# A change to a kernel

A Trainium2 kernel in Tile for eight cores. Each change is traced through the code before it is run; then its result is given, and at the end why.

## The inputs

From the reference program:

~~~python
D_MODEL = 2048
BATCH = 1
SEQ = 256
DEPTH = 1
CHUNK = 64
N_META = 16
D_MIX = D_MODEL
D_POOL = D_MIX // 2
POOL_WINDOWS = (2, 4, 8, 16)
N_POOL_GROUPS = len(POOL_WINDOWS)
POOL_GROUP = D_POOL // N_POOL_GROUPS
D_ATT = D_MIX - D_POOL
HEAD_DIM = 128
N_HEADS = D_ATT // HEAD_DIM
D_IN = D_POOL + 3 * D_ATT + N_HEADS
D_FF = ((8 * D_MODEL // 3 + 255) // 256) * 256
Q_BLOCK = 128
EPS = 1e-6
kernel_name = "hymba_pool_fox_macaron_block"
_drawn_inputs = setup_float32
def setup_float32(seed: int = 0) -> dict:
    key = jax.random.key(0)
    ks = jax.random.split(key, 20)
    f32 = jnp.float32
    def nrm(k, shape, s):
        return jax.random.normal(k, shape, f32) * s
    def gain(k, shape):
        return 1.0 + 0.05 * jax.random.normal(k, shape, f32)
    return {
        "x": jax.random.normal(ks[0], (BATCH, SEQ, D_MODEL), f32),
        "meta_tokens": nrm(ks[1], (N_META, D_MODEL), 1.0),
        "ffn1_norm": gain(ks[2], (DEPTH, D_MODEL)),
        "ffn1_w_gate": nrm(ks[3], (DEPTH, D_MODEL, D_FF), D_MODEL ** -0.5),
        "ffn1_w_up": nrm(ks[4], (DEPTH, D_MODEL, D_FF), D_MODEL ** -0.5),
        "ffn1_w_down": nrm(ks[5], (DEPTH, D_FF, D_MODEL), D_FF ** -0.5),
        "mix_norm": gain(ks[6], (DEPTH, D_MODEL)),
        "w_in": nrm(ks[7], (DEPTH, D_MODEL, D_IN), D_MODEL ** -0.5),
        "b_forget": jax.random.uniform(ks[8], (DEPTH, N_HEADS), f32, minval=1.0, maxval=5.0),
        "q_norm": gain(ks[9], (DEPTH, HEAD_DIM)),
        "k_norm": gain(ks[10], (DEPTH, HEAD_DIM)),
        "pool_w": nrm(ks[11], (DEPTH, N_POOL_GROUPS, POOL_GROUP, POOL_GROUP), POOL_GROUP ** -0.5),
        "pool_scale": 1.0 + 0.1 * jax.random.normal(ks[12], (DEPTH, D_POOL), f32),
        "w_out": nrm(ks[13], (DEPTH, D_MIX, D_MODEL), D_MIX ** -0.5),
        "ffn2_norm": gain(ks[14], (DEPTH, D_MODEL)),
        "ffn2_w_gate": nrm(ks[15], (DEPTH, D_MODEL, D_FF), D_MODEL ** -0.5),
        "ffn2_w_up": nrm(ks[16], (DEPTH, D_MODEL, D_FF), D_MODEL ** -0.5),
        "ffn2_w_down": nrm(ks[17], (DEPTH, D_FF, D_MODEL), D_FF ** -0.5),
    }
def setup_float32(seed=0):
    import zlib
    import numpy as np
    out = dict(_drawn_inputs(seed))
    spreads = {}
    factors = {'q_norm': 6.121, 'k_norm': 6.045, 'ffn2_norm': 3.357}
    for name, (base, spread) in spreads.items():
        noise = np.random.default_rng([zlib.crc32(name.encode()), seed]).standard_normal(out[name].shape)
        drawn = base * np.exp(spread * noise) if base else spread * noise
        out[name] = __import__('jax').numpy.asarray(drawn.astype(out[name].dtype))
    for name, factor in factors.items():
        out[name] = (out[name] * factor).astype(out[name].dtype)
    return out
def setup_inputs():
    return {k: jnp.asarray(v).astype(jnp.bfloat16) for k, v in setup_float32(0).items()}
~~~

## The kernel

This version passes the check below.

~~~python
import ml_dtypes
import numpy as np
import concourse.bass as bass
import concourse.tile as tile
from concourse import masks, mybir
from concourse.kernels.custom_comms.operand import get_peer_info
from concourse.libnrt import PhysicalAddress, logical_to_physical_core_id
BF = mybir.dt.bfloat16
F32 = mybir.dt.float32
F32R = mybir.dt.float32r
AF = mybir.ActivationFunctionType
OP = mybir.AluOpType
ET = mybir.EngineType
CORES = ("core_a", "core_b", "hbm")
GROUPS = [list(range(8))]
D = 2048
T = 272
NM = 16
S = 256
FF = 704
EPS = 1e-6
BIG = 1e30
KT = 16
HO = (0, 144)
HW = (144, 128)
LN_EXP = "natural_log_exp_and_others"
SILU = "silu_and_others"
def input_shard_spec():
    return {
        "ffn1_w_gate": (None, None, CORES),
        "ffn1_w_up": (None, None, CORES),
        "ffn1_w_down": (None, CORES, None),
        "ffn2_w_gate": (None, None, CORES),
        "ffn2_w_up": (None, None, CORES),
        "ffn2_w_down": (None, None, CORES),
        "w_out": (None, None, CORES),
        "pool_w": (None, ("core_a", "core_b"), None, "hbm"),
        "pool_scale": (None, CORES),
    }
def _tables():
    bf = ml_dtypes.bfloat16
    q = np.arange(128)[:, None]
    k = np.arange(T)[None, :]
    mask = np.zeros((128, 144 + T), np.float32)
    mask[:, 0:144] = np.where(k <= NM + q, 0.0, BIG)[:, 0:144]
    mask[:, 144:] = np.where(k <= 144 + q, 0.0, BIG)
    full = np.zeros((8, T, S), np.float32)
    sel = np.zeros((8, 72, 384), np.float32)
    for core in range(8):
        w = (2, 4, 8, 16)[core // 2]
        for j in range(S):
            t = j + NM
            full[core, t - w + 1 : t + 1, j] += 1.0 / w
            full[core, t, j] -= 1.0
        for r in range(8):
            sel[core, r * 9 + 8, 0:128] = 1.0
            sel[core, r * 9 + core, 128:256] = 1.0
            sel[core, r * 9 + 8, 256:384] = 128.0 * EPS / D
    band = np.zeros((8, 128, 4, 128), np.float32)
    band[:, :, 0] = full[:, 0:128, 0:128]
    band[:, 0:16, 1] = full[:, 128:144, 0:128]
    band[:, 0:16, 2] = full[:, 128:144, 128:256]
    band[:, :, 3] = full[:, 144:272, 128:256]
    return mask.astype(bf), band.astype(bf), sel
def kernel(tc, ins, outs):
    nc = tc.nc
    with tc.manual_schedule(engines={ET.PE, ET.Activation, ET.DVE, ET.SP}):
        _body(tc, nc, ins, outs[0])
def _body(tc, nc, ins, out):
    pe, dve, act, pool, sp = nc.tensor, nc.vector, nc.scalar, nc.gpsimd, nc.sync
    pid = sp.partition_id()
    pidp = pool.partition_id()
    pidd = dve.partition_id()
    mask, band, sel = _tables()
    d_mask = nc.inline_tensor(mask, name="mask_tab")
    d_band = nc.inline_tensor(band, name="band_tab")
    d_sel = nc.inline_tensor(sel, name="sel_tab")
    SYNC = mybir.DependencyInfo(mybir.DependencyClass.Sync, mybir.DependencyReason.DATA)
    last = []
    def wload(o, i, after=None, depth=3, q=None):
        x = (q or sp).dma_start(out=o, in_=i)
        if depth and len(last) >= depth:
            tc.add_manual_dep(x.ins, last[-depth].ins.name, SYNC, reason="pace")
        if after is not None:
            tc.add_manual_dep(x.ins, after.ins.name, SYNC, reason="turn")
        last.append(x)
    def sload(o, i):
        x = pool.dma_start(out=o, in_=i)
        tc.add_manual_dep(x.ins, last[12].ins.name, SYNC, reason="turn")
    with (
        tc.sbuf_pool(name="sb", bufs=1) as sb,
        tc.sbuf_pool(name="wk", bufs=2) as wk,
        tc.psum_pool(name="ps", bufs=6) as ps,
        tc.psum_pool(name="pt", bufs=2) as pt,
    ):
        xrow = sb.tile([128, 2, D], BF, name="xrow", tag="late")
        xmeta = sb.tile([16, D], BF, name="xmeta", tag="lateh")
        nrm = sb.tile([16, 128], BF, name="nrm")
        xv = ins["x"][0].rearrange("(b p) d -> p b d", p=128)
        def load_x(c, q=None):
            cs = slice(c * 512, c * 512 + 512)
            wload(xrow[:, :, cs], xv[:, :, cs], depth=0, q=q)
        load_x(0, act)
        wload(xmeta[:], ins["meta_tokens"][:, :], depth=0, q=act)
        wload(nrm[:], ins["ffn1_norm"][0].rearrange("(k p) -> k p", p=128), depth=0, q=act)
        act.preload_act_table_set(LN_EXP)
        hidr = sb.tile([128, 40 * S], BF, name="hidr")
        warm = hidr[:, 0:512]
        dve.memset(warm, 0.0)
        ident = sb.tile([128, 128], BF, name="ident")
        masks.make_identity(nc, ident[:])
        ident = ident[:]
        ones = sb.tile([128, 128], BF, name="ones")
        dve.memset(ones[:], 1.0)
        onesf = sb.tile([128, 128], F32R, name="onesf")
        dve.memset(onesf[:].bitcast(F32), 1.0)
        epst = sb.tile([128, 1], F32, name="epst")
        dve.memset(epst[:], EPS)
        eps2 = sb.tile([128, 1], F32, name="eps2")
        dve.memset(eps2[:], EPS * EPS)
        ssq = sb.tile([128, 15], F32, name="ssq")
        dve.memset(ssq[:], 0.0)
        wf = sb.tile([128, 2, 128], BF, name="wf")
        dve.memset(wf[:], 0.0)
        sq1 = sb.tile([128, 128], BF, name="sq1")
        dve.memset(sq1[:], 0.0)
        dve.memset(sq1[:, 8:9], 1.0)
        gu = {}
        def gu_tiles(n):
            gu[n] = [sb.tile([128, 4, 2 * FF], BF, name=f"{n}_gu{c}", tag=f"wgu{c}") for c in range(4)]
            g = ins[n + "_w_gate"][0].rearrange("(k p) f -> p k f", p=128)
            u = ins[n + "_w_up"][0].rearrange("(k p) f -> p k f", p=128)
            return g, u
        g1_, u1_ = gu_tiles("ffn1")
        for c in range(4):
            for kk in (slice(0, 2), slice(2, 4)):
                kd = slice(c * 4 + kk.start, c * 4 + kk.stop)
                wload(gu["ffn1"][c][:, kk, 320:FF], g1_[:, kd, 320:FF], depth=0)
                wload(gu["ffn1"][c][:, kk, FF + 320 :], u1_[:, kd, 320:FF], depth=0)
            if c < 3:
                load_x(c + 1)
        for c in range(4):
            kd = slice(c * 4, c * 4 + 4)
            wload(gu["ffn1"][c][:, :, FF : FF + 320], u1_[:, kd, 0:320], depth=0)
        for c in range(2):
            kd = slice(c * 4, c * 4 + 4)
            wload(gu["ffn1"][c][:, :, 0:320], g1_[:, kd, 0:320], depth=0)
        xsl = sb.tile([128, 2, 256], BF, name="xsl")
        xslm = sb.tile([16, 256], BF, name="xslm")
        sload(xsl[:], ins["x"][0, :, bass.ds(pidp * 256, 256)].rearrange("(b p) d -> p b d", p=128))
        sload(xslm[:], ins["meta_tokens"][:, bass.ds(pidp * 256, 256)])
        sload(wf[:, :, 0:8], ins["w_in"][0, bass.ds(pidp * 256, 256), 4096:4104].rearrange("(m p) f -> p m f", p=128))
        for c in range(2, 4):
            kd = slice(c * 4, c * 4 + 4)
            wload(gu["ffn1"][c][:, :, 0:320], g1_[:, kd, 0:320], depth=0)
        rows = sb.tile([16, 128], BF, name="rows")
        dve.memset(rows[:], 0.0)
        sload(rows[0:2, :], ins["mix_norm"][0, bass.ds(pidp * 256, 256)].rearrange("(m p) -> m p", p=128))
        sload(rows[2:4, :], ins["ffn2_norm"][0, bass.ds(pidp * 256, 256)].rearrange("(m p) -> m p", p=128))
        sload(rows[4:5, :], ins["q_norm"][:, :])
        sload(rows[5:6, :], ins["k_norm"][:, :])
        sload(rows[6:7, :], ins["pool_scale"][:, :])
        wd1 = sb.tile([128, 5, D], BF, name="wd1", tag="wd1")
        wd1h = sb.tile([128, 1280], BF, name="wd1h", tag="wd1h")
        wd1v = ins["ffn1_w_down"][0]
        wload(wd1h[0:64, 0:768], wd1v[640:704, 0:768], depth=0)
        wload(wd1h[64:128, 0:768], wd1v[640:704, 768:1536], depth=0)
        wload(wd1h[0:64, 768:1280], wd1v[640:704, 1536:2048], depth=0)
        for j in (3, 4, 0, 1, 2):
            wload(wd1[:, j], wd1v[j * 128 : j * 128 + 128], depth=0)
        def dn_tiles(n, tag):
            return (
                sb.tile([128, 5, 8, 256], BF, name=tag, tag=tag),
                sb.tile([128, 4, 256], BF, name=tag + "h", tag=tag + "h"),
            )
        def load_dn(n, tiles):
            w = ins[n + "_w_down"][0].rearrange("(r f) c -> f r c", r=8)
            for j in range(5):
                wload(tiles[0][:, j], w[j * 128 : j * 128 + 128])
            wload(tiles[1][0:64], w[640:704, 0:4])
            wload(tiles[1][64:128], w[640:704, 4:8])
        bfr = sb.tile([1, 1], BF, name="bfr")
        sload(bfr[:], ins["b_forget"][:, bass.ds(pidp, 1)])
        selt = sb.tile([72, 384], F32R, name="selt")
        sload(selt[:], d_sel[bass.ds(pidp, 1), :, :].rearrange("o p t -> p (o t)"))
        maskt = sb.tile([128, 144 + T], BF, name="maskt")
        sload(maskt[:], d_mask[:, :])
        bandt = sb.tile([128, 4, 128], BF, name="bandt")
        sload(bandt[:], d_band[bass.ds(pidp, 1), :, :, :].rearrange("o p b t -> p (o b) t"))
        def warmup(n):
            for _ in range(n):
                p = ps.tile([128, 512], F32, name="pwarm", tag="acc")
                pe.matmul(p[:], warm[:, 0:128], warm, start=True, stop=True)
        warmup(6)
        gT = sb.tile([128, 16], F32, name="gT")
        p0 = pt.tile([128, 16], BF, name="p0", tag="t")
        pe.transpose(p0[:], nrm[:], ident[0:16, 0:16])
        dve.tensor_copy(gT[:], p0[:])
        xT = sb.tile([128, KT, T], BF, name="xT", tag="xT")
        p0 = pt.tile([128, KT, 16], BF, name="pmeta", tag="t")
        for k in range(KT):
            pe.transpose(p0[:, k, :], xmeta[:, k * 128 : k * 128 + 128], ident[0:16, 0:16])
        dve.tensor_tensor(xT[:, :, 0:16], p0[:], gT[:].unsqueeze(2).to_broadcast([128, KT, 16]), op=OP.mult)
        def trans_chunk(c, fill=0):
            for k in range(c * 4, c * 4 + 4):
                trans(k, fill)
        def trans(k, fill=0):
            if True:
                ks = slice(k * 128, k * 128 + 128)
                p = pt.tile([128, S], BF, name="ptx", tag="t")
                pe.transpose(p[:, 0:128], xrow[:, 0, ks], ident)
                pe.transpose(p[:, 128:256], xrow[:, 1, ks], ident)
                warmup(fill)
                if k % 2 == 0 or k > 4 and k % 4 == 3:
                    dve.tensor_scalar(xT[:, k, 16:], p[:], gT[:, k : k + 1], None, op0=OP.mult)
                else:
                    act.activation(xT[:, k, 16:], p[:], AF.Copy, scale=gT[:, k : k + 1])
        def gcol(i):
            return 640 if i < 0 else i * 128
        def ucol(i):
            return 768 + i * 128
        colA = [gcol(3), gcol(4), ucol(2), ucol(3), ucol(4)]
        accA = []
        def mm_chunk(c, ks=range(4)):
            for k in (c * 4 + i for i in ks):
                for i, col in enumerate(colA):
                    pe.matmul(accA[i][:], gu["ffn1"][c][:, k - c * 4, col : col + 128], xT[:, k, :], start=k == 0, stop=k == KT - 1)
        junk = sb.tile([128, D], BF, name="junk", tag="wo")
        def xsq(b, q):
            cs = slice(q * 512, q * 512 + 512)
            i = 7 + b * 4 + q
            act.activation(junk[:, cs], xrow[:, b, cs], AF.Square, accum_out=ssq[:, i : i + 1])
        junk2 = sb.tile([16, D], BF, name="junk2", tag="pw")
        def msq(q):
            cs = slice(q * 512, q * 512 + 512)
            dve.scalar_tensor_tensor(junk2[:, cs], xmeta[:, cs], 1.0, xmeta[:, cs], op0=OP.mult, op1=OP.mult, accum_out=ssq[0:16, 3 + q : 4 + q])
        trans(0, 1)
        trans(1)
        trans(2)
        accA += [ps.tile([128, T], F32, name=f"accA{i}", tag="acc") for i in range(5)]
        sq_at = {0: ((0, 0),), 1: ((1, 0),), 2: ((0, 1),), 3: ((1, 1),), 5: ((0, 2),), 6: ((1, 2),), 8: ((0, 3),), 9: ((1, 3),)}
        for k in range(14):
            mm_chunk(k // 4, (k % 4,))
            if k < 13:
                trans(k + 3)
            for b, q in sq_at.get(k, ()):
                xsq(b, q)
            if k in (1, 3, 5, 7):
                msq(k // 2)
        dve.tensor_reduce(ssq[:, 0:3], ssq[:, 3:15].rearrange("p (b q) -> p b q", q=4), axis=mybir.AxisListType.X, op=OP.add)
        act.activation(ssq[:, 0:3], ssq[:, 0:3], AF.Ln, scale=1.0 / D, bias=epst[:, 0:1])
        act.activation(ssq[:, 0:3], ssq[:, 0:3], AF.Exp, scale=-0.5)
        act.preload_act_table_set(SILU)
        mm_chunk(3, range(2, 4))
        rb1 = sb.tile([128, T], F32, name="rb1")
        prb = pt.tile([128, T], F32, name="prb", tag="t")
        for col, n_, idx in ((0, 16, 0), (16, 128, 1), (144, 128, 2)):
            dg = wk.tile([128, 128], F32R, name="dg", tag=("z", "rr", "sc")[idx], bufs=1)
            dve.tensor_scalar(dg[:, 0:n_], ident[:, 0:n_], ssq[:, idx : idx + 1], None, op0=OP.mult)
            pe.matmul(prb[:, col : col + n_], onesf[:], dg[:, 0:n_], start=True, stop=True)
        dve.tensor_copy(rb1[:], prb[:])
        lo, hi = slice(0, 64), slice(64, 128)
        def proj(n, col, rhs, W, ks=range(KT), p=None):
            if p is None:
                p = ps.tile([128, W], F32, name="pgu", tag="acc")
            for k in ks:
                pe.matmul(p[:], gu[n][k // 4][:, k % 4, col : col + 128], rhs(k), start=k == ks_first, stop=k == ks_last)
            return p
        ks_first, ks_last = 0, KT - 1
        def sw(cc, dst, src, sem):
            inc = cc.remote_dma_broadcast_einops(dst, src, remote_sem=sem, repeat="R p f -> S p R f")
            cc.wait_inc(sem, inc, acquire=[dst])
            return cc.last_trigger
        def ranks(arm):
            rank, node = arm.logical % 8, arm.node_id_4
            return rank, lambda r: PhysicalAddress.from_phys(logical_to_physical_core_id(arm.logical - rank + r, node), node_id=node)
        def gather0(cc, dst, src, sem):
            for arm in tc.SwitchCoreId([ET.Pool], n=128):
                rank, core = ranks(arm)
                to = core(0)
                masks_ = [get_peer_info(core(r), to).peer_dma_mask for r in range(8)]
                cc.remote_dma(dst[:, rank], src, remote_sem=sem, pid=to.pnc, routing_id=to.rid, dma_engine_mask=masks_[rank])
                if rank == 0:
                    cc.wait_inc(sem, sum(m.bit_count() for m in masks_), acquire=[dst])
        hid = hidr[:].rearrange("p (j r t) -> p j r t", j=5, r=8)
        def xchg(side, h, m):
            o = side * 4352 + (m * 1152 if h == 0 else 2304 + m * 1024)
            return hidr[:, o : o + 8 * HW[h]].rearrange("p (r t) -> p r t", r=8)
        hgA = sb.tile([128, 2, 8, 144], BF, name="hgA")
        hgB = sb.tile([128, 2, 8, 128], BF, name="hgB")
        hgh = (hgA, hgB)
        stA = sb.tile([72, 144], F32R, name="stA")
        stB = sb.tile([72, 128], F32R, name="stB")
        sth = (stA, stB)
        class Glu:
            def __init__(self, cc, rb, W, off, sems, nm):
                self.cc, self.rb, self.W, self.off, self.sems, self.nm = cc, rb, W, off, sems, nm
                self.g = {}
                self.u = {}
                self.inc = 0
            def _u(self, i):
                if i not in self.u:
                    self.u[i] = wk.tile([128, self.W], BF, name=f"u{self.nm}", tag="u", bufs=7)
                return self.u[i]
            def gate(self, i, p):
                self.g[i] = wk.tile([128, self.W], BF, name=f"g{self.nm}", tag="g", bufs=4)
                dve.tensor_tensor(self.g[i][:], p[:], self.rb[:], op=OP.mult)
            def up(self, i, p):
                dve.tensor_tensor(self._u(i)[hi], p[lo], self.rb[lo], op=OP.mult)
                dve.tensor_tensor(self._u(i + 1)[lo], p[hi], self.rb[hi], op=OP.mult)
            def mixed(self, p):
                self.g[5] = wk.tile([128, self.W], BF, name=f"gh{self.nm}", tag="gh", bufs=2)
                dve.tensor_tensor(self.g[5][lo], p[lo], self.rb[lo], op=OP.mult)
                dve.tensor_tensor(self._u(0)[lo], p[hi], self.rb[hi], op=OP.mult)
            def make(self, i, o):
                n_ = 128 if i < 5 else 64
                s1 = wk.tile([128, self.W], BF, name="s1", tag="s1")
                act.activation(s1[0:n_], self.g[i][0:n_], AF.Silu)
                dve.tensor_tensor(o[0:n_], s1[0:n_], self.u[i][0:n_], op=OP.mult)
            def send(self, i):
                n_ = 128 if i < 5 else 64
                hm = wk.tile([128, self.W], BF, name="hm", tag="hm", bufs=3)
                self.make(i, hm)
                cs = slice(self.off, self.off + self.W)
                dst = hid[:, i, :, cs] if i < 5 else hidh[0:64, :, cs]
                self.inc += self.cc.remote_dma_broadcast_einops(dst, hm[0:n_], remote_sem=self.sems, repeat="R p f -> S p R f")
            def arrive(self):
                cs = slice(self.off, self.off + self.W)
                self.cc.wait_inc(self.sems, self.inc, acquire=[hid[:, :, :, cs], hidh[0:64, :, cs]])
                dve.tensor_copy(hidh[hi, 0:4, cs], hidh[lo, 4:8, cs])
        h0T = sb.tile([128, 2, T], BF, name="h0T")
        hgain = sb.tile([128, 2, T], F32, name="hgain")
        h1T = sb.tile([128, 2, T], F32, name="h1T")
        hgs = sb.tile([128, 2, T], BF, name="hgs")
        sqs = sb.tile([128, 2, T], BF, name="sqs")
        gc = sb.tile([128, 16], F32, name="gc")
        gqk = sb.tile([128, 1], F32, name="gqk")
        bcol = sb.tile([128, 1], F32, name="bcol")
        nbcol = sb.tile([128, 1], F32, name="nbcol")
        wi = sb.tile([128, 4, KT, 128], BF, name="wi", tag="late")
        wid = ins["w_in"][0].rearrange("(r m p) f -> p m r f", m=2, p=128)
        hm1 = sb.tile([128, 6, T], BF, name="hm1")
        with tc.collective(replica_groups=GROUPS, shared_outs=[hidr[:], hgA[:], hgB[:], stA[:], stB[:], wi[:]], sems=16) as cc:
            sems = cc.sems
            x1 = lambda k: xT[:, k, :]
            G = Glu(cc, rb1, T, 0, None, "1")
            G.gate(3, accA[0])
            G.up(2, accA[2])
            G.gate(4, accA[1])
            G.up(3, accA[3])
            G.make(3, hm1[:, 3, :])
            G.up(4, accA[4])
            G.make(4, hm1[:, 4, :])
            G.mixed(proj("ffn1", gcol(-1), x1, T))
            G.make(5, hm1[:, 5, :])
            dve.tensor_copy(hm1[hi, 5, :], hm1[lo, 5, :])
            G.up(0, proj("ffn1", ucol(0), x1, T))
            G.gate(0, proj("ffn1", gcol(0), x1, T))
            G.make(0, hm1[:, 0, :])
            for m in range(2):
                ms = slice(m * 128, m * 128 + 128)
                p = pt.tile([128, T], BF, name="ptx", tag="t")
                pe.transpose(p[:, 0:16], xslm[:, ms], ident[0:16, 0:16])
                pe.transpose(p[:, 16:144], xsl[:, 0, ms], ident)
                pe.transpose(p[:, 144:272], xsl[:, 1, ms], ident)
                act.copy(h0T[:, m, :], p[:])
            G.up(1, proj("ffn1", ucol(1), x1, T))
            G.gate(1, proj("ffn1", gcol(1), x1, T))
            G.make(1, hm1[:, 1, :])
            G.gate(2, proj("ffn1", gcol(2), x1, T))
            G.make(2, hm1[:, 2, :])
            act.preload_act_table_set(LN_EXP)
            wcol = (1024, 2048, 3072, 0)
            wl = [sb.tile([128, 2, 8, 256], BF, name=f"wl{b}", tag=f"wgu{b}") for b in range(2)]
            wst = sb.tile([128, 4, 8, 128], BF, name="wst", tag="wgu2")
            for c in range(4):
                src = wid[:, bass.ds(pid % 2, 1), :, bass.ds((pid // 2) * 256 + wcol[c], 256)]
                wload(wl[c // 2][:, c % 2], src.rearrange("p o r f -> p (o r) f"))
            def wi_split(c):
                mine = pidd % 2
                x = wl[c // 2][:, c % 2]
                dve.tensor_copy(wst[:, c], x[:, :, bass.ds(128 - mine * 128, 128)])
                dve.tensor_copy(wi[:, c, bass.ds(mine * 8, 8), :], x[:, :, bass.ds(mine * 128, 128)])
            def wi_swap(b):
                total = set()
                for arm in tc.SwitchCoreId([ET.Pool], n=128):
                    rank, core = ranks(arm)
                    to = core(rank ^ 1)
                    mask = get_peer_info(core(rank), to).peer_dma_mask
                    for c in (2 * b, 2 * b + 1):
                        o = (rank % 2) * 8
                        cc.remote_dma(
                            wi[:, c, o : o + 8, :], wst[:, c], remote_sem=sems[12 + b], local_sem=sems[14 + b],
                            pid=to.pnc, routing_id=to.rid, dma_engine_mask=mask,
                        )
                    total.add((2 * get_peer_info(to, core(rank)).peer_dma_mask.bit_count(), 2 * mask.bit_count()))
                ((got, sent),) = total
                cs = slice(2 * b, 2 * b + 2)
                cc.wait_inc(sems[12 + b], got, acquire=[wi[:, cs]])
                cc.wait_inc(sems[14 + b], sent, acquire_for_writing=[wst[:, cs]])
            p = pt.tile([128, 16], BF, name="pgc", tag="t")
            pe.transpose(p[:], rows[:], ident[0:16, 0:16])
            dve.tensor_copy(gc[:], p[:])
            ghalf = sb.tile([128, 2], F32, name="ghalf")
            dve.tensor_scalar(ghalf[:], gc[:, 0:2], 0.5, None, op0=OP.mult)
            for m in range(2):
                dve.tensor_scalar(hgain[:, m, :], h0T[:, m, :], gc[:, m : m + 1], None, op0=OP.mult)
            dve.scalar_tensor_tensor(gqk[:], gc[:, 4:5], -float(1.0 / np.sqrt(np.float32(128.0))), gc[:, 5:6], op0=OP.mult, op1=OP.mult)
            p = pt.tile([128, 1], F32, name="pb", tag="t")
            pe.matmul(p[:], ones[0:1, :], bfr[0:1, 0:1], start=True, stop=True)
            dve.tensor_copy(bcol[:], p[:])
            dve.tensor_scalar(nbcol[:], p[:], -1.0, None, op0=OP.mult)
            fin = sb.tile([128, 2, 8, 256], BF, name="fin", tag="xT")
            dve.memset(fin[:], 0.0)
            st2 = sb.tile([128, 2, 128], F32R, name="st2")
            dve.memset(st2[:].bitcast(F32), 0.0)
            vpA = sb.tile([128, 2, 256], BF, name="vpA")
            dve.memset(vpA[:], 0.0)
            vpB = sb.tile([128, 2, 128], BF, name="vpB")
            pbA = sb.tile([128, 256], BF, name="pbA")
            dve.memset(pbA[:], 0.0)
            pbB = sb.tile([128, T], BF, name="pbB")
            ones16 = sb.tile([128, 128], BF, name="ones16")
            dve.memset(ones16[:], 0.0)
            dve.memset(ones16[0:16, :], 1.0)
            def down1(h, m, at=0, mid=None):
                W = HW[h]
                cs = slice(HO[h], HO[h] + W)
                nb = 3
                banks = [ps.tile([128, nb, W], F32, name=f"pd{h}{m}", tag="acc") for _ in range(0, 8, nb)]
                snd = xchg(0, h, m)
                full = (3, 4, 0, 1, 2)
                def one(d, j):
                    o = banks[d // nb][:, d % nb, :]
                    col = slice(d * 256 + m * 128, d * 256 + m * 128 + 128)
                    final = d % nb == nb - 1 or d == 7
                    if j < 5:
                        pe.matmul(o, wd1[:, j, col], hm1[:, j, cs], start=False, stop=final and j == full[-1])
                    else:
                        side = hi if d // 3 == 1 else lo
                        c0 = (d % 3 + 3 * (d // 6)) * 256 + m * 128
                        pe.matmul(o, wd1h[side, c0 : c0 + 128], hm1[side, 5, cs], start=firsts[d // nb], stop=False)
                        firsts[d // nb] = False
                def evac(b):
                    lo_, hi_ = b * nb, min(8, b * nb + nb)
                    src = banks[b][:, 0 : hi_ - lo_, :]
                    if b == 1 or (b == 2 and (h, m) == (1, 1)):
                        return act.copy(snd[:, lo_:hi_], src)
                    return dve.tensor_copy(snd[:, lo_:hi_], src)
                firsts = [True] * len(banks)
                for d in (0, 3, 1, 4, 2, 5, 6, 7):
                    one(d, 5)
                if (h, m) == (0, 0):
                    for part in (full[0:4], full[4:]):
                        for d in range(8):
                            for j in part:
                                one(d, j)
                    for b in range(len(banks)):
                        end = evac(b)
                else:
                    for b in range(len(banks)):
                        for d in range(b * nb, min(8, b * nb + nb)):
                            for j in full:
                                one(d, j)
                        end = evac(b)
                        if b == at and mid is not None:
                            mid()
                sem = sems[2 * h + m]
                dst = xchg(1, h, m)
                inc = cc.remote_dma_broadcast_einops(dst, snd, remote_sem=sem, rearrange="R p S w -> S p R w")
                cc.wait_inc(sem, inc, acquire=[dst])
                return end
            def sum1(h, m, on_pe):
                rcv = xchg(1, h, m)
                if on_pe:
                    p = pt.tile([128, HW[h]], F32, name="psum1", tag="t")
                    for r in range(8):
                        pe.matmul(p[:], ident, rcv[:, r, :], start=r == 0, stop=r == 7)
                else:
                    p = wk.tile([128, HW[h]], F32, name="dsum1", tag="dsum", bufs=1)
                    dve.tensor_reduce(p[:], rcv.rearrange("p r t -> p t r"), axis=mybir.AxisListType.X, op=OP.add)
                return fin1(h, m, p)
            def fin1(h, m, p):
                cs = slice(HO[h], HO[h] + HW[h])
                tg = dve.scalar_tensor_tensor(hgs[:, m, cs], p[:], ghalf[:, m : m + 1], hgain[:, m, cs], op0=OP.mult, op1=OP.add)
                sw(cc, hgh[h][:, m], hgs[:, m, cs], sems[6 + 3 * h + m])
                dve.scalar_tensor_tensor(h1T[:, m, cs], p[:], 0.5, h0T[:, m, cs], op0=OP.mult, op1=OP.add)
                act.activation(sqs[:, m, cs], h1T[:, m, cs], AF.Square)
                dve.tensor_scalar(hgain[:, m, cs], h1T[:, m, cs], gc[:, 2 + m : 3 + m], None, op0=OP.mult)
                return tg
            def stat1(h):
                cs = slice(HO[h], HO[h] + HW[h])
                p = pt.tile([128, HW[h]], F32, name="pst", tag="t")
                for m in range(2):
                    pe.matmul(p[:], wf[:, m, :], hgs[:, m, cs], start=m == 0, stop=False)
                for m in range(2):
                    pe.matmul(p[:], sq1[:], sqs[:, m, cs], start=False, stop=m == 1)
                sts = wk.tile([9, HW[h]], F32R, name="sts", tag="sts")
                act.copy(sts[:], p[0:9, :])
                inc = cc.remote_dma_broadcast_einops(sth[h][:], sts[:], remote_sem=sems[8 + 3 * h], repeat="R p f -> S (R p) f")
                cc.wait_inc(sems[8 + 3 * h], inc, acquire=[sth[h][:]])
                return cc.last_trigger
            pw = sb.tile([128, 2, 128], BF, name="pw")
            pairx = sb.tile([128, 2, 2, 128], BF, name="pairx")
            wo = sb.tile([128, KT, 256], BF, name="wo", tag="wo")
            wov = ins["w_out"][0].rearrange("(k p) c -> p k c", p=128)
            wi_split(0)
            wi_split(1)
            wi_swap(0)
            down1(0, 0)
            e01 = down1(0, 1, 0, lambda: wi_split(2))
            wi_split(3)
            wi_swap(1)
            for c in range(4):
                wload(wo[:, c * 4 : c * 4 + 4], wov[:, c * 4 : c * 4 + 4], None if c else e01, 2)
            sum1(0, 0, False)
            down1(1, 0, 0, lambda: sum1(0, 1, False))
            down1(1, 1, 1, lambda: stat1(0))
            tg10 = sum1(1, 0, False)
            g2_, u2_ = gu_tiles("ffn2")
            def load_gu2(grp, depth, after=None):
                for c in range(4):
                    t = gu["ffn2"][c]
                    for h in range(2):
                        k2 = slice(h * 2, h * 2 + 2)
                        kd = slice(c * 4 + h * 2, c * 4 + h * 2 + 2)
                        if grp == 0:
                            wload(t[:, k2, 320:FF], g2_[:, kd, 320:FF], after, depth)
                            after = None
                            wload(t[:, k2, FF + 320 :], u2_[:, kd, 320:FF], depth=depth)
                        else:
                            wload(t[:, k2, FF : FF + 320], u2_[:, kd, 0:320], after, depth)
                            after = None
                            wload(t[:, k2, 0:320], g2_[:, kd, 0:320], depth=depth)
            zz = {}
            rb2 = {}
            kn = sb.tile([128, T], F32R, name="kn")
            cum = sb.tile([128, T], F32, name="cum")
            vp = sb.tile([128, 3, 2, 128], BF, name="vp")
            ex = sb.tile([128, 64, 128], BF, name="ex", tag="wd1")
            mixr = ex[:, 0:32].rearrange("p (h c r) f -> p h c r f", h=2, c=2)
            h2g = ex[:, 32:64].rearrange("p (h m r) f -> p h m r f", h=2, m=2)
            def win(h, m, cs):
                if not zz:
                    pass
                for c in cs:
                    if (h, c // 2) not in zz:
                        zz[h, c // 2] = ps.tile([128, 2, HW[h]], F32, name=f"pz{h}{c}", tag="acc")
                    p = zz[h, c // 2]
                    for r in range(8):
                        pe.matmul(
                            p[:, c % 2, :], wi[:, c, 8 * m + r, :], hgh[h][:, m, r, :],
                            start=m == 0 and c % 2 == 0 and r == 0, stop=m == 1 and c % 2 == 1 and r == 7,
                        )
            def stats(h):
                W = HW[h]
                p = ps.tile([128, 2, W], F32, name="psel", tag="acc")
                pe.matmul(p[:, 0, :], selt[:, 0:128], sth[h][:], start=True, stop=True)
                pe.matmul(p[:, 1, :], selt[:, 128:256], sth[h][:], start=True, stop=True)
                rb = sb.tile([128, W], F32, name=f"rb2{h}")
                act.activation(rb[:], p[:, 0, :], AF.Ln, scale=1.0 / D, bias=epst[:, 0:1])
                act.activation(rb[:], rb[:], AF.Exp, scale=-0.5)
                rb2[h] = rb
                return p
            def flog(h, p):
                W = HW[h]
                fl = wk.tile([128, W], F32, name="fl", tag="fl", bufs=1)
                dve.tensor_tensor(fl[:], p[:, 1, :], rb2[h][:], op=OP.mult)
                return fl
            def forget(h, fl):
                W = HW[h]
                cs = slice(HO[h], HO[h] + W)
                fa = wk.tile([128, W], F32, name="fa", tag="fa", bufs=1)
                mn = wk.tile([128, W], F32, name="mn", tag="mn", bufs=1)
                dve.tensor_scalar(mn[:], fl[:], bcol[:, 0:1], 0.0, op0=OP.add, op1=OP.min)
                dve.scalar_tensor_tensor(fa[:], mn[:], 2.0, fl[:], op0=OP.mult, op1=OP.subtract)
                act.activation(fa[:], fa[:], AF.Exp, bias=nbcol[:, 0:1])
                act.activation(fa[:], fa[:], AF.Ln, bias=1.0)
                return mn, fa
            def forget2(h, mn, fa):
                W = HW[h]
                cs = slice(HO[h], HO[h] + W)
                init = 0.0 if h == 0 else cum[:, 143:144]
                dve.tensor_tensor_scan(cum[:, cs], mn[:], fa[:], init, op0=OP.add, op1=OP.subtract)
            def norm1(h):
                zs = wk.tile([128, 2, HW[h]], BF, name="zs", tag="zs")
                act.activation(zs[:], zz[h, 0][:], AF.Square)
                return zs
            def norm2(h, zs):
                W = HW[h]
                p = ps.tile([128, 2, W], F32, name="pn", tag="acc")
                pe.matmul(p[:], selt[:, 256:384], sth[h][:].unsqueeze(1).to_broadcast([72, 2, W]), start=True, stop=False)
                pe.matmul(p[:], ones[:], zs[:], start=False, stop=True)
                rr = wk.tile([128, 2, W], F32, name="rr", tag="rr", bufs=1)
                act.activation(rr[:], p[:], AF.Ln, scale=1.0 / 128, bias=eps2[:, 0:1])
                act.activation(rr[:], rr[:], AF.Exp, scale=-0.5)
                return rr
            def norm3(h, rr):
                W = HW[h]
                cs = slice(HO[h], HO[h] + W)
                q0 = W - 128
                qn = sb.tile([128, 128], F32R, name=f"qn{h}")
                dve.scalar_tensor_tensor(qn[:], zz[h, 0][:, 0, q0:], gqk[:, 0:1], rr[:, 0, q0:], op0=OP.mult, op1=OP.mult)
                dve.tensor_tensor(kn[:, cs], zz[h, 0][:, 1, :], rr[:, 1, :], op=OP.mult)
                return qn
            def vp1(h):
                W = HW[h]
                t = (vpA, vpB)[h]
                dve.tensor_tensor(t[:, :, 0:W], zz[h, 1][:], rb2[h][:].unsqueeze(1).to_broadcast([128, 2, W]), op=OP.mult)
                return t
            def vp2(h, t):
                p = pt.tile([128, 4, 128], BF, name="pvt", tag="t")
                for c in range(2):
                    pe.transpose(p[:, c, :], t[:, c, 0:128], ident)
                    if h == 0:
                        pe.transpose(p[:, 2 + c, :], t[:, c, 128:256], ident)
                if h == 0:
                    dve.tensor_copy(vp[:, 0:2], p[:])
                else:
                    act.copy(vp[:, 2], p[:, 0:2])
            def pooled(h):
                p = pt.tile([128, 128], F32, name="ppool", tag="t")
                if h == 0:
                    pe.matmul(p[:], vp[:, 0, 1, :], bandt[:, 0], start=True, stop=False)
                    pe.matmul(p[:], vp[:, 1, 1, :], bandt[:, 1], start=False, stop=True)
                else:
                    pe.matmul(p[:], vp[:, 1, 1, :], bandt[:, 2], start=True, stop=False)
                    pe.matmul(p[:], vp[:, 2, 1, :], bandt[:, 3], start=False, stop=True)
                po = wk.tile([128, 128], BF, name="pooled", tag="pooled")
                act.copy(po[:], p[:])
                total = set()
                for arm in tc.SwitchCoreId([ET.Pool], n=128):
                    rank, core = ranks(arm)
                    for r in (rank, rank ^ 1):
                        to, m = core(r), get_peer_info(core(rank), core(r)).peer_dma_mask
                        cc2.remote_dma(pairx[:, h, rank % 2], po[:], remote_sem=s3[5 + h], local_sem=s3[7 + h], pid=to.pnc, routing_id=to.rid, dma_engine_mask=m)
                    total.add(sum(get_peer_info(core(r), core(rank)).peer_dma_mask.bit_count() for r in (rank, rank ^ 1)))
                assert len(total) == 1
                total = total.pop()
                cc2.wait_inc(s3[5 + h], total, acquire=[pairx[:, h]])
                cc2.wait_inc(s3[7 + h], total, acquire_for_writing=[po[:]])
            def score(h, qn):
                nk = 144 if h == 0 else T
                p = ps.tile([128, nk], F32, name="pscore", tag="acc")
                pe.matmul(p[:], ident, maskt[:, 0:144] if h == 0 else maskt[:, 144:], start=True, stop=False)
                pe.matmul(p[:], qn[:], kn[:, 0:nk], start=False, stop=True)
                sc = wk.tile([128, T], F32, name="sc", tag="sc", bufs=1)
                mx = wk.tile([128, 1], F32, name="mx", tag="mx")
                dve.tensor_tensor_reduce(sc[:, 0:nk], p[:], cum[:, 0:nk], 1.0, 3e38, op0=OP.add, op1=OP.min, accum_out=mx[:])
                pb_ = (pbA, pbB)[h]
                act.activation(pb_[:, 0:nk], sc[:, 0:nk], AF.Exp, bias=mx[:, 0:1], scale=-1.0)
                return pb_
            def probT(h, pb_):
                p = pt.tile([128, 3, 128], BF, name="ppt", tag="t")
                t = wk.tile([128, 3, 128], BF, name="prT", tag="prT")
                pe.transpose(p[:, 0, :], pb_[:, 0:128], ident)
                if h == 1:
                    pe.transpose(p[:, 1, :], pb_[:, 144:272], ident)
                pe.transpose(p[:, 2, :], pb_[:, 128:256], ident)
                n = slice(0, 3, 2 - h)
                dve.tensor_copy(t[:, n], p[:, n])
                return t
            def attend(h, t):
                p = pt.tile([128, 128], F32, name="po", tag="t")
                q = pt.tile([128, 128], F32, name="prow", tag="t")
                for i in (1, 0):
                    o = q[:] if i else p[:]
                    l = lambda b: vp[:, b, 0, :] if i == 0 else (ones16 if b == 1 else ones)[:]
                    pe.matmul(o, l(0), t[:, 0], start=True, stop=False)
                    if h == 1:
                        pe.matmul(o, l(2), t[:, 1], start=False, stop=False)
                    pe.matmul(o, l(1), t[:, 2], start=False, stop=True)
                rs = wk.tile([128, 128], F32, name="rs", tag="z", bufs=1)
                act.activation(rs[:], q[:], AF.Ln)
                act.activation(rs[:], rs[:], AF.Exp, scale=-1.0)
                return p, rs
            def attend2(h, p, rs):
                at = wk.tile([128, 128], BF, name="att", tag="att")
                tg = dve.tensor_tensor(at[:], p[:], rs[:], op=OP.mult)
                sw(cc2, mixr[:, h, 1], at[:], s2[2 + h])
                return tg
            win(0, 0, range(4))
            psA = stats(0)
            win(0, 1, (0,))
            tgB = sum1(1, 1, True)
            win(0, 1, (1,))
            zsA = norm1(0)
            win(1, 0, (0,))
            stat1(1)
            rrA = norm2(0, zsA)
            flA = flog(0, psA)
            mfA = forget(0, flA)
            win(1, 0, (1,))
            win(0, 1, (2, 3))
            sload(pw[:], ins["pool_w"][0, 0].rearrange("(m p) c -> p m c", p=128))
            load_gu2(0, 3, tg10)
        hidh = sb.tile([128, 8, S], BF, name="hidh", tag="wd1h")
        with tc.collective(replica_groups=GROUPS, shared_outs=[ex[:], pairx[:], st2[0:8], hidr[:], hidh[0:64], fin[:]], sems=19) as cc2:
            s2, s3, cc3 = cc2.sems[0:10], cc2.sems[10:19], cc2
            h2T = sb.tile([128, 2, S], F32R, name="h2T")
            h2s = sb.tile([128, 2, S], BF, name="h2s")
            sq2 = sb.tile([128, 2, S], BF, name="sq2")
            ph = {}
            rb3 = {}
            def mixmm(h):
                p = pt.tile([128, 128], F32, name="pmx", tag="t")
                for m in range(2):
                    pe.matmul(p[:], pw[:, m, :], pairx[:, h, m, :], start=m == 0, stop=m == 1)
                mx = wk.tile([128, 128], BF, name="mixo", tag="mixo")
                act.activation(mx[:], p[:], AF.Copy, scale=gc[:, 6:7])
                sw(cc2, mixr[:, h, 0], mx[:], s2[h])
            def wout(h, m, part):
                if part == 1:
                    ph[h, m] = ps.tile([128, 128], F32, name=f"ph{h}{m}", tag="acc")
                p = ph[h, m]
                for k in range(8):
                    src = mixr[:, h, part, k, :]
                    pe.matmul(p[:], wo[:, part * 8 + k, m * 128 : m * 128 + 128], src, start=part == 1 and k == 0, stop=part == 0 and k == 7)
            def fin2(h, m):
                cs = slice(h * 128, h * 128 + 128)
                c1 = slice(NM + h * 128, NM + h * 128 + 128)
                dve.scalar_tensor_tensor(h2s[:, m, cs], ph[h, m][:], gc[:, 2 + m : 3 + m], hgain[:, m, c1], op0=OP.mult, op1=OP.add)
                sw(cc2, h2g[:, h, m], h2s[:, m, cs], s2[4 + 3 * h + m])
                dve.tensor_tensor(h2T[:, m, cs], ph[h, m][:], h1T[:, m, c1], op=OP.add)
                act.activation(sq2[:, m, cs], h2T[:, m, cs], AF.Square)
            def stat2(h):
                cs = slice(h * 128, h * 128 + 128)
                p = pt.tile([128, 128], F32, name="pst2", tag="t")
                for m in range(2):
                    pe.matmul(p[:], ones[:], sq2[:, m, cs], start=m == 0, stop=m == 1)
                sts = wk.tile([1, 128], F32R, name="sts2", tag="sts2")
                act.copy(sts[:], p[0:1, :])
                inc = cc2.remote_dma_broadcast_einops(st2[0:8, h], sts[:], remote_sem=s2[6 + 3 * h], repeat="R p f -> S (R p) f")
                cc2.wait_inc(s2[6 + 3 * h], inc, acquire=[st2[0:8, h]])
            def rstd3(h):
                rb = sb.tile([128, 128], F32, name=f"rb3{h}")
                p = pt.tile([128, 128], F32, name="prs2", tag="t")
                pe.matmul(p[:], onesf[:], st2[:, h], start=True, stop=True)
                act.activation(rb[:], p[:], AF.Ln, scale=1.0 / D, bias=epst[:, 0:1])
                act.activation(rb[:], rb[:], AF.Exp, scale=-0.5)
                rb3[h] = rb
            order = list(range(0, KT, 2)) + list(range(1, KT, 2))
            ks_first, ks_last = order[0], order[-1]
            cols2 = (("u", 2), ("g", 3), ("u", 3), ("g", 4), ("u", 4))
            acc2 = {}
            def ffn2a(h, part):
                if h not in acc2:
                    b0 = ps.tile([128, 4, 128], F32, name="pgu", tag="acc")
                    b1 = ps.tile([128, 128], F32, name="pgu", tag="acc")
                    acc2[h] = [b0[:, i, :] for i in range(4)] + [b1[:]]
                for k in part:
                    for i, (kind, t) in enumerate(cols2):
                        col = gcol(t) if kind == "g" else ucol(t)
                        pe.matmul(
                            acc2[h][i], gu["ffn2"][k // 4][:, k % 4, col : col + 128], h2g[:, h, k % 2, k // 2, :],
                            start=k == order[0] and i in (0, 4), stop=k == order[-1] and i in (3, 4),
                        )
            GL = {}
            def ffn2b(h):
                GL[h] = G = Glu(cc3, rb3[h], 128, h * 128, s3[h], "2")
                for p, (kind, i) in zip(acc2[h], cols2):
                    (G.gate if kind == "g" else G.up)(i, p)
                    if kind == "u" and i > 2:
                        G.send(i)
            qA = norm3(0, rrA)
            forget2(0, *mfA)
            tvA = vp1(0)
            win(1, 1, (0, 1))
            zsB = norm1(1)
            psB = stats(1)
            vp2(0, tvA)
            rrB = norm2(1, zsB)
            prA = score(0, qA)
            flB = flog(1, psB)
            mfB = forget(1, flB)
            win(1, 0, (2, 3))
            pooled(0)
            tA_ = probT(0, prA)
            qB = norm3(1, rrB)
            forget2(1, *mfB)
            win(1, 1, (2,))
            prB = score(1, qB)
            win(1, 1, (3,))
            rsA = attend(0, tA_)
            wd2 = dn_tiles("ffn2", "late")
            tvB = vp1(1)
            tatA = attend2(0, *rsA)
            load_gu2(1, 4, tatA)
            vp2(1, tvB)
            tB_ = probT(1, prB)
            mixmm(0)
            pooled(1)
            rsB = attend(1, tB_)
            attend2(1, *rsB)
            wout(0, 0, 1)
            wout(0, 1, 1)
            wout(0, 0, 0)
            fin2(0, 0)
            wout(0, 1, 0)
            fin2(0, 1)
            mixmm(1)
            wout(1, 0, 1)
            stat2(0)
            wout(1, 1, 1)
            ffn2a(0, order[0:8])
            wout(1, 0, 0)
            fin2(1, 0)
            wout(1, 1, 0)
            fin2(1, 1)
            rstd3(0)
            ffn2a(0, order[8:16])
            stat2(1)
            load_dn("ffn2", wd2)
            identf = sb.tile([128, 128], F32R, name="identf")
            dve.tensor_copy(identf[:], ident)
            h2n = sb.tile([128, 2, 256], F32, name="h2n")
            def resid(h):
                p = pt.tile([128, 256], F32R, name="ph2", tag="t")
                for m in range(2):
                    pe.transpose(p[:, m * 128 : m * 128 + 128], h2T[:, m, h * 128 : h * 128 + 128], identf[:])
                act.copy(h2n[:, h, :], p[:])
            ffn2a(1, order[0:8])
            rstd3(1)
            act.preload_act_table_set(SILU)
            ffn2b(0)
            ffn2a(1, order[8:16])
            ffn2b(1)
            for h in range(2):
                xs = lambda k: h2g[:, h, k % 2, k // 2, :]
                G = GL[h]
                G.mixed(proj("ffn2", gcol(-1), xs, 128, order))
                G.send(5)
                for i in range(3):
                    if i < 2:
                        G.up(i, proj("ffn2", ucol(i), xs, 128, order))
                    G.gate(i, proj("ffn2", gcol(i), xs, 128, order))
                    G.send(i)
                    if h == 1 and i == 1:
                        GL[0].arrive()
                resid(h)
            GL[1].arrive()
            def down2(h, cols, p):
                bs = slice(h * 128, h * 128 + 128)
                for j in (3, 4, 0, 1, 2, 5):
                    for r in range(8 if j < 5 else 4):
                        if j < 5:
                            pe.matmul(p[:], hid[:, j, r, bs], wd2[0][:, j, r, cols], start=j == 3 and r == 0, stop=False)
                        else:
                            pe.matmul(p[:], hidh[:, r, bs], wd2[1][:, r, cols], start=False, stop=r == 3)
            for i, (h, c0, n_) in enumerate(((0, 0, 256), (1, 0, 128), (1, 128, 128))):
                cols = slice(c0, c0 + n_)
                p = ps.tile([128, n_], F32, name="pd2", tag="acc")
                down2(h, cols, p)
                fo = wk.tile([128, n_], BF, name="fo", tag=f"fo{i}", bufs=1)
                dve.scalar_tensor_tensor(fo[:], p[:], 0.5, h2n[:, h, cols], op0=OP.mult, op1=OP.add)
                gather0(cc3, fin[:, h, :, cols], fo[:], s3[2 + i])
                if c0 + n_ == 256:
                    sp.dma_start(out=out[0, h * 128 : h * 128 + 128, :], in_=fin[:, h].rearrange("p r f -> p (r f)"))
~~~

## The check

Each version is built for the chip and then run in the instruction-level simulator with its race detector on. The run must end, and the outputs must be finite and agree with the reference within bounds. A version can fail by a data race, a semaphore race, a deadlock, NaN or inf, wrong values, a read of memory that it has not written, or a refusal by the build. The simulator fills memory that was never written with NaN and refuses most reads of bytes that still belong to an earlier tile. Tile gives a tile its slot at its first write; tiles of one tag take their slots in the order in which the code first writes them, while other ready work may be reordered; a deadlock over slots is found when the kernel is built.

## Change 1, to the kernel above

~~~diff
--- before.py
+++ after.py
@@ -70,7 +70,6 @@
     pe, dve, act, pool, sp = nc.tensor, nc.vector, nc.scalar, nc.gpsimd, nc.sync
     pid = sp.partition_id()
     pidp = pool.partition_id()
-    pidd = dve.partition_id()
     mask, band, sel = _tables()
     d_mask = nc.inline_tensor(mask, name="mask_tab")
     d_band = nc.inline_tensor(band, name="band_tab")
@@ -230,7 +229,7 @@
             cs = slice(q * 512, q * 512 + 512)
             i = 7 + b * 4 + q
             act.activation(junk[:, cs], xrow[:, b, cs], AF.Square, accum_out=ssq[:, i : i + 1])
-        junk2 = sb.tile([16, D], BF, name="junk2", tag="pw")
+        junk2 = sb.tile([16, D], BF, name="junk2", tag="fj")
         def msq(q):
             cs = slice(q * 512, q * 512 + 512)
             dve.scalar_tensor_tensor(junk2[:, cs], xmeta[:, cs], 1.0, xmeta[:, cs], op0=OP.mult, op1=OP.mult, accum_out=ssq[0:16, 3 + q : 4 + q])
@@ -340,6 +339,18 @@
         wi = sb.tile([128, 4, KT, 128], BF, name="wi", tag="late")
         wid = ins["w_in"][0].rearrange("(r m p) f -> p m r f", m=2, p=128)
         hm1 = sb.tile([128, 6, T], BF, name="hm1")
+        fin = sb.tile([128, 2, 8, 256], BF, name="fin", tag="fj")
+        st2 = sb.tile([128, 2, 128], F32R, name="st2")
+        vpA = sb.tile([128, 2, 256], BF, name="vpA")
+        vpB = sb.tile([128, 2, 128], BF, name="vpB")
+        pbA = sb.tile([128, 256], BF, name="pbA")
+        pbB = sb.tile([128, T], BF, name="pbB")
+        ones16 = sb.tile([128, 128], BF, name="ones16")
+        for t in (fin, st2, vpA, pbA, ones16):
+            pool.memset(t[:].bitcast(F32) if t is st2 else t[:], 0.0)
+        pool.memset(ones16[0:16, :], 1.0)
+        pidd = dve.partition_id()
+        pida = act.partition_id()
         with tc.collective(replica_groups=GROUPS, shared_outs=[hidr[:], hgA[:], hgB[:], stA[:], stB[:], wi[:]], sems=16) as cc:
             sems = cc.sems
             x1 = lambda k: xT[:, k, :]
@@ -377,10 +388,9 @@
                 src = wid[:, bass.ds(pid % 2, 1), :, bass.ds((pid // 2) * 256 + wcol[c], 256)]
                 wload(wl[c // 2][:, c % 2], src.rearrange("p o r f -> p (o r) f"))
             def wi_split(c):
-                mine = pidd % 2
                 x = wl[c // 2][:, c % 2]
-                dve.tensor_copy(wst[:, c], x[:, :, bass.ds(128 - mine * 128, 128)])
-                dve.tensor_copy(wi[:, c, bass.ds(mine * 8, 8), :], x[:, :, bass.ds(mine * 128, 128)])
+                dve.tensor_copy(wst[:, c], x[:, :, bass.ds(128 - (pidd % 2) * 128, 128)])
+                act.copy(wi[:, c, bass.ds((pida % 2) * 8, 8), :], x[:, :, bass.ds((pida % 2) * 128, 128)])
             def wi_swap(b):
                 total = set()
                 for arm in tc.SwitchCoreId([ET.Pool], n=128):
@@ -410,19 +420,6 @@
             pe.matmul(p[:], ones[0:1, :], bfr[0:1, 0:1], start=True, stop=True)
             dve.tensor_copy(bcol[:], p[:])
             dve.tensor_scalar(nbcol[:], p[:], -1.0, None, op0=OP.mult)
-            fin = sb.tile([128, 2, 8, 256], BF, name="fin", tag="xT")
-            dve.memset(fin[:], 0.0)
-            st2 = sb.tile([128, 2, 128], F32R, name="st2")
-            dve.memset(st2[:].bitcast(F32), 0.0)
-            vpA = sb.tile([128, 2, 256], BF, name="vpA")
-            dve.memset(vpA[:], 0.0)
-            vpB = sb.tile([128, 2, 128], BF, name="vpB")
-            pbA = sb.tile([128, 256], BF, name="pbA")
-            dve.memset(pbA[:], 0.0)
-            pbB = sb.tile([128, T], BF, name="pbB")
-            ones16 = sb.tile([128, 128], BF, name="ones16")
-            dve.memset(ones16[:], 0.0)
-            dve.memset(ones16[0:16, :], 1.0)
             def down1(h, m, at=0, mid=None):
                 W = HW[h]
                 cs = slice(HO[h], HO[h] + W)
@@ -505,9 +502,9 @@
             wo = sb.tile([128, KT, 256], BF, name="wo", tag="wo")
             wov = ins["w_out"][0].rearrange("(k p) c -> p k c", p=128)
             wi_split(0)
+            down1(0, 0)
             wi_split(1)
             wi_swap(0)
-            down1(0, 0)
             e01 = down1(0, 1, 0, lambda: wi_split(2))
             wi_split(3)
             wi_swap(1)
~~~

### Trace

1. Hunks in diff order.
- `pidd = dve.partition_id()` leaves the top of the body.
- `junk2` moves from tag `pw` to tag `fj`, leaving `pw` to the [128, 2, 128] tile.
- `fin` joins `fj` instead of `xT`. `fin`, `st2`, `vpA`, `pbA` and `ones16` are created before the first collective and zeroed by Pool. `pidd` and a new `pida` are read there.
- `wi_split`: DVE still writes `wst[:, c]`; the copy into `wi` goes to ACT with `pida`.
- The old tile block with its DVE memsets disappears.
- `down1(0, 0)` now sits between `wi_split(0)` and `wi_split(1)`, ahead of `wi_swap(0)`.

2. Space. Does a separate slot for `fin` fit? `fin` takes 2·8·256·2 = 8192 bytes; `pw` drops from 4096 to 512; `xT` stays at 8704. Growth is 4608 bytes, so the total is formed.
- `sb`, the large tags: late 20480, lateh 4096, hidr 20480, wgu0..3 45056, wd1 20480, wd1h 4096, xT 8704, wo 8192, fj 8192, pw 512: 140288.
- `sb`, early small tiles: nrm 256, ident 256, ones 256, onesf 512, epst/eps2/ssq 128, wf 512, sq1 256, xsl/xslm 1536, rows 256, bfr 32, selt 1536, maskt 832, bandt 1024, gT 64, rb1 1088: 8544.
- `sb`, middle: hgA/hgB 8704, stA/stB 1088, h0T 1088, hgain and h1T 4352, hgs and sqs 2176, four column tiles 160, hm1 3264, ghalf 32: 20864.
- `sb`, late: st2 1024, vpA/vpB/pbA/pbB/ones16 2848, pairx 1024, rb2 1088, kn/cum 2176, vp 1536, h2T/h2s/sq2 4096, rb3 1024, identf 512, h2n 2048, qn 1024: 18400.
- `wk`: z/rr/sc 2752, u 3808, g 2176, gh 1088, s1 1088, hm 768, dsum 576, sts 1152, fl/fa/mn 1728, zs 1152, pooled 512, mx 64, prT 1536, att and mixo 1024, sts2 1024, fo 1024: 21472.
The sum is 209568. The Trainium skill's SBUF page leaves about 208 KiB, 212992 bytes. The visible tiles leave about 3,300 bytes; hidden scratch in the builder's helpers is not printed.

3. Slot `fj`. Can the zeroing of `fin` hit `junk2`? `msq(k // 2)` runs for k = 1, 3, 5, 7, so quarters 0 to 3 are all issued on DVE before `fin` is created. `fin`'s first write is the Pool memset, which takes the slot once the accesses of `junk2` release it. Could Pool's wait block something DVE needs first? The four `msq` need `xmeta`, loaded on ACT's queue, and the zeroed `ssq`. DVE's preceding transposes' copies need `ident` and `gT`. The identity is made earlier in the code, and the memset of `fin` is not ready until after `msq(3)`, so no cycle forms.

4. Are the Pool memsets legal? All five targets are SBUF. `st2` goes through `t[:].bitcast(F32) if t is st2`, the same view as the removed line. `ones16` is zeroed over 128 partitions, then `ones16[0:16, :]` is set to 1. The GPSIMD page warns that consecutive Pool instructions are not a barrier between Q7 cores, but partitions 0 to 15 belong to core 0 in both instructions. The overlap is thus within one core, and Tile also tracks the write after write.

5. Are the zeroed bytes still those later read?
- `vpA` is filled over columns 0:144 by `vp1(0)`; `vp2` transposes 128:256, so columns 144:256 need the zeros. They are written once, in a `bufs=1` tile of its own tag.
- `pbA` has the same form: 0:144 from `score`, 128:256 read by `probT`.
- `st2[0:8]` receives remote rows and rows 8:128 stay zero for `onesf`.
- `vpB` and `pbB` are fully written before use.
Each reader is on another engine and gets a tracked dependency on Pool.

6. `fin` and `st2` are `shared_outs` of `cc2`. May a peer's write precede the local memset? The memsets come before even the first collective, and `cc2` names both buffers on entry. Peers' stores of `fo` and `sts` belong to that collective. Between memset and entry stand the first collective's exchanges, each requiring Pool work. Moving the writer from DVE to Pool does not remove the declared dependency.

7. Core ids. `pidd` is read before `cc` and used only in `wi_split`; no earlier line names it. `pida` belongs to ACT and appears only in `act.copy`, so neither engine uses the other's register. For an even core the DVE slice starts at 128 and ACT's source at 0 with destination rows 0:8. For an odd core they start at 0 and 128 with destination rows 8:16. Both sides of the ACT copy are [128, 8, 128] bf16, and the expressions equal the old ones. `copy` sits in every activation set by the ScalarE page, so the preloaded `LN_EXP` serves.

8. `wi` written by ACT while a peer writes it. Do they overlap? The sender writes `wi[:, c, o : o + 8, :]` with `o = (rank % 2) * 8` into `rank ^ 1`. Rank 3 writes rows 8:16 of rank 2, whose ACT writes 0:8. They are disjoint. `tag="late"` passes from `xrow` to `wi`; `xrow`'s readers finish before the entry that shares `wi`. The later PE reads in `win` follow both the ACT writes and `cc.wait_inc(sems[12 + b], got, acquire=[wi[:, cs]])`. If register-held offsets make the tracker treat the entire `wi` as touched, ACT's copy for c = 2 waits for swap 0. That swap needs `wst[:, 0:2]` from each peer's DVE, issued before c = 2.

9. `wst` and `wl`. `wi_swap(0)` sends c = 0 and 1; both DVE copies now stand before it, one on each side of `down1(0, 0)`. `wi_split(2)` writes a different quarter. `wl[0]` and `wl[1]` now have two readers each, DVE and ACT. Reuse by `load_gu2(0, 3, tg10)` must wait for the last ACT copy, in `wi_split(3)`. ACT reaches it after `down1(0, 1)`, which needs nothing from the ffn2 loads.

10. New order around `down1(0, 0)`. ACT: copy 0, bank 1's evacuation, copy 1, copy 2, then bank 1 of `down1(0, 1)`. DVE: split 0, banks 0 and 2, split 1, bank 0, split 2. Copy 0 waits for a `wl` DMA that follows the ffn1 projections and earlier loads, none needing the down products. PE uses 3 of 6 banks per call; the next three are free after the projections are evacuated. On Pool the broadcast on `sems[0]` and its wait precede swap 0. Every core reaches that broadcast without any swap, so no cross-core cycle arises. Swap counters 12 to 15 keep their totals, and no increment is shared with `sems[0]`.

11. Removed DVE block. `xT` loses its successor `fin`, which only relaxes a wait. `pw` no longer waits for `junk2`; its load still carries the pacing dependency and its only readers are in `mixmm`.

12. Weighing. No certain fault was found. The riskiest new access is ACT's dynamic write into `wi` beside the peer's remote write, closed by the `(pida % 2) * 8` against `(rank % 2) * 8` halves and the acquire on `wi[:, cs]`. Remaining doubt lies in the about 3,300 spare bytes and in tracking the Pool-written shared buffers. The forecast is a pass.

Verdict before the run: it passes the check (chance of passing: 85 in 100).

### Result

The version passed the check.

## Why change 1 passed

A near version deadlocked:

~~~text
concourse.bass_interp.DeadlockException: Deadlock detected!
Tile pw_633 (needed by I-1560, InstDMACopy from kernel.py::87) is waiting for a slot of tag 'pw' (without tag= or offset=, a tile's tag is its name) of pool 'sb' (bufs=1); all of that tag's slots are held by fin_433.
If the tiles on a line above must be live at the same time, raise bufs= for their tag or give some of them another tag.
Core 0, ins I-1995, InstMatmult from kernel.py::705 deadlocked waiting for instruction I-1560, InstDMACopy from kernel.py::87 to complete in instruction I-1995
[cut]
~~~

From that version to this one:

~~~diff
--- before.py
+++ after.py
@@ -230,5 +230,5 @@
             i = 7 + b * 4 + q
             act.activation(junk[:, cs], xrow[:, b, cs], AF.Square, accum_out=ssq[:, i : i + 1])
-        junk2 = sb.tile([16, D], BF, name="junk2", tag="pw")
+        junk2 = sb.tile([16, D], BF, name="junk2", tag="fj")
         def msq(q):
             cs = slice(q * 512, q * 512 + 512)
@@ -340,5 +340,5 @@
         wid = ins["w_in"][0].rearrange("(r m p) f -> p m r f", m=2, p=128)
         hm1 = sb.tile([128, 6, T], BF, name="hm1")
-        fin = sb.tile([128, 2, 8, 256], BF, name="fin", tag="pw")
+        fin = sb.tile([128, 2, 8, 256], BF, name="fin", tag="fj")
         st2 = sb.tile([128, 2, 128], F32R, name="st2")
         vpA = sb.tile([128, 2, 256], BF, name="vpA")
~~~

The place most likely to break was the pool slot of `fin`. It is zeroed before the first collective and last read by `sp.dma_start(out=out[0, ...], in_=fin[:, h]...)` at the kernel's end, so it holds its slot almost throughout.

In the near version it had `tag="pw"` in `sb` with `bufs=1`. That tag is also the default one of `pw = sb.tile([128, 2, 128], BF, name="pw")`. The message names this exactly: `pw_633` waits for a slot held by `fin_433`. I-1560, the copy issued by `sload(pw[:], ...)`, therefore cannot start, and I-1995 waits for it; from the code that is likely the `pw[:, m, :]` matmul in `mixmm`. The output that would release `fin` depends on `mixmm` through `wout`, `fin2` and `down2`, so the cycle is closed.

Here `tag="fj"` breaks it. The only tiles of that tag are `junk2`, dead after `msq(3)`, and `fin`; no later tile asks for the slot, and `pw` is alone in its own. The rule, from the message and Tile's slot notes, is that a tile waits until an earlier tile of a one-slot tag is released.

Moving `junk2` too makes both fit: with it left on `pw`, the sum of printed tiles would be 209568 + 3584 = 213152 bytes, above the about 212,800 usable (not run).

On a chip. No chip run of this version is shown, and a pass in the simulator leaves that open.

The trace in hindsight. The forecast was right. Steps 1, 3 and 11 came nearest: `pw` is left to its own tile and `junk2` dies before `fin`. None says that `fin` lives to the end and that no later tile uses `fj`; step 12 ranks the `wi` halves as riskiest instead.

Step 3 is false in "wait only for a weight DMA, and `rows` also for a DVE memset": the DMA, `last[12]`, is the load of `x` by `load_x(2)`, and `wf` too is zeroed by `dve.memset(wf[:], 0.0)` before its `sload`. Step 10 is false in "On Pool the broadcast on `sems[0]` and its wait precede swap 0": by default `cc.wait_inc` itself executes nothing, and later users of `dst` wait for the count.

Steps 6 and 8 rest on a guess about what collective entry orders. The sum of 209568 recounts correctly; the pass settles the space doubt and, for the simulator, the Pool-written shared buffers.

To carry over. When a long-lived tile is created earlier or given another tag of a one-slot pool, list every later tile of that tag, default-name tags included, and check that none is needed for the long-lived tile's last read.
